# PSUM split into two four-bank pools, with the FFN down projection accumulating onto a residual seeded by the scalar engine

A Trainium2 kernel in Tile, reviewed for correctness before it was run.

## The reference

~~~python
import jax, jax.numpy as jnp
from jax import lax
import numpy as np
D_MODEL = 2048
BATCH = 1
SEQ = 256
DEPTH = 1
CHUNK = 64
N_MEM = 256
HG_WIDTH = D_MODEL // 2
HG_KDIM = 128
HG_HEADS = HG_WIDTH // HG_KDIM
HG_VDIM = HG_WIDTH // HG_HEADS
LRU_WIDTH = D_MODEL // 2
LRU_BLOCKS = 8
LRU_BLOCK = LRU_WIDTH // LRU_BLOCKS
CONV_WIDTH = 4
LRU_C = 8.0
XA_HEADS = 4
XA_HEAD_DIM = D_MODEL // XA_HEADS
D_FF = 256 * ((8 * D_MODEL // 3 + 255) // 256)
N_BRANCH = 2
IN_COLS = 4 * HG_WIDTH + 2 * LRU_WIDTH + N_BRANCH * D_MODEL
EPS = 1e-6
kernel_name = 'hybrid_hgrn2_rglru_gated_merge_macaron'
def rms_norm(x, g):
    xf = x.astype(jnp.float32)
    y = xf * lax.rsqrt(jnp.mean(xf * xf, axis=-1, keepdims=True) + EPS)
    return (y * g.astype(jnp.float32)).astype(x.dtype)
def swiglu(h, w_up, w_down):
    gate, up = jnp.split(h @ w_up, 2, axis=-1)
    return (jax.nn.silu(gate) * up) @ w_down
def hgrn2_chunked(q, f_logit, v, lb):
    B, S, H, K = q.shape
    V = v.shape[-1]
    nc = S // CHUNK
    qf = jax.nn.silu(q.astype(jnp.float32))
    f = lb + (1.0 - lb) * jax.nn.sigmoid(f_logit.astype(jnp.float32))
    log_f = jnp.log(f)
    k = 1.0 - f
    vf = v.astype(jnp.float32)
    def to_chunks(t):
        return t.reshape(B, nc, CHUNK, H, t.shape[-1]).transpose(1, 0, 3, 2, 4)
    tri = jnp.tril(jnp.ones((CHUNK, CHUNK), dtype=bool))
    def step(state, inp):
        qc, kc, vc, gc = inp
        b = jnp.cumsum(gc, axis=2)
        o_inter = jnp.einsum('bhtk,bhkv->bhtv', qc * jnp.exp(b), state)
        rel = b[:, :, :, None, :] - b[:, :, None, :, :]
        decay = jnp.where(tri[None, None, :, :, None], jnp.exp(jnp.minimum(rel, 0.0)), 0.0)
        scores = jnp.einsum('bhtk,bhsk,bhtsk->bhts', qc, kc, decay)
        o_intra = jnp.einsum('bhts,bhsv->bhtv', scores, vc)
        b_last = b[:, :, -1, :]
        k_dec = kc * jnp.exp(b_last[:, :, None, :] - b)
        state = jnp.exp(b_last)[..., None] * state + jnp.einsum('bhsk,bhsv->bhkv', k_dec, vc)
        return state, o_inter + o_intra
    state0 = jnp.zeros((B, H, K, V), jnp.float32)
    _, o = lax.scan(step, state0, (to_chunks(qf), to_chunks(k), to_chunks(vf), to_chunks(log_f)))
    return o.transpose(1, 0, 3, 2, 4).reshape(B, S, H, V)
def rglru_branch(xb, gate, conv_w, conv_b, wa, ba, wx, bx, lam):
    B, S, W = xb.shape
    xp = jnp.pad(xb, ((0, 0), (CONV_WIDTH - 1, 0), (0, 0)))
    xc = conv_b
    for j in range(CONV_WIDTH):
        xc = xc + xp[:, CONV_WIDTH - 1 - j:CONV_WIDTH - 1 - j + S, :] * conv_w[j]
    blocks = xc.reshape(B, S, LRU_BLOCKS, LRU_BLOCK)
    r = jax.nn.sigmoid((jnp.einsum('bsnh,nhk->bsnk', blocks, wa).reshape(B, S, W) + ba).astype(jnp.float32))
    i = jax.nn.sigmoid((jnp.einsum('bsnh,nhk->bsnk', blocks, wx).reshape(B, S, W) + bx).astype(jnp.float32))
    log_a = LRU_C * r * jax.nn.log_sigmoid(lam.astype(jnp.float32))
    a = jnp.exp(log_a)
    mult = jnp.sqrt(-jnp.expm1(2.0 * log_a))
    mult = jnp.where((jnp.arange(S) == 0)[None, :, None], 1.0, mult)
    u = xc.astype(jnp.float32) * i * mult
    def combine(c1, c2):
        a1, b1 = c1
        a2, b2 = c2
        return (a1 * a2, a2 * b1 + b2)
    _, h = lax.associative_scan(combine, (a, u), axis=1)
    return (h * jax.nn.gelu(gate.astype(jnp.float32))).astype(xb.dtype)
def cross_attention(h, m, wq, wkv, wo):
    B, S, D = h.shape
    M = m.shape[1]
    q = (h @ wq).reshape(B, S, XA_HEADS, XA_HEAD_DIM)
    k, v = jnp.split(m @ wkv, 2, axis=-1)
    k = k.reshape(B, M, XA_HEADS, XA_HEAD_DIM)
    v = v.reshape(B, M, XA_HEADS, XA_HEAD_DIM)
    s = jnp.einsum('bshd,bmhd->bhsm', q, k).astype(jnp.float32) * (XA_HEAD_DIM ** -0.5)
    p = jax.nn.softmax(s, axis=-1).astype(v.dtype)
    o = jnp.einsum('bhsm,bmhd->bshd', p, v).reshape(B, S, D)
    return o @ wo
def setup_inputs(seed: int = 0) -> dict:
    key = jax.random.key(seed)
    ks = jax.random.split(key, 32)
    f32 = jnp.float32
    def nrm(k, shape, fan_in):
        return jax.random.normal(k, shape, f32) * (fan_in ** -0.5)
    def gain(k, shape):
        return 1.0 + 0.05 * jax.random.normal(k, shape, f32)
    def bias(k, shape):
        return 0.01 * jax.random.normal(k, shape, f32)
    u = jax.random.uniform(ks[16], (DEPTH, LRU_WIDTH), f32, minval=0.9, maxval=0.999)
    p = u ** (1.0 / LRU_C)
    lam = jnp.log(p) - jnp.log1p(-p)
    return {
        'x': jax.random.normal(ks[0], (BATCH, SEQ, D_MODEL), f32),
        'mem': jax.random.normal(ks[1], (BATCH, N_MEM, D_MODEL), f32),
        'ffn1_norm': gain(ks[2], (DEPTH, D_MODEL)),
        'ffn1_w_up': nrm(ks[3], (DEPTH, D_MODEL, 2 * D_FF), D_MODEL),
        'ffn1_w_down': nrm(ks[4], (DEPTH, D_FF, D_MODEL), D_FF),
        'mix_norm': gain(ks[5], (DEPTH, D_MODEL)),
        'w_in': nrm(ks[6], (DEPTH, D_MODEL, IN_COLS), D_MODEL),
        'b_gate': bias(ks[7], (DEPTH, N_BRANCH, D_MODEL)),
        'hgrn_lb_logits': 0.5 * jax.random.normal(ks[8], (DEPTH + 1, HG_WIDTH), f32),
        'hgrn_norm': gain(ks[9], (DEPTH, HG_WIDTH)),
        'conv_w': 0.5 * jax.random.normal(ks[10], (DEPTH, CONV_WIDTH, LRU_WIDTH), f32),
        'conv_b': bias(ks[11], (DEPTH, LRU_WIDTH)),
        'lru_wa': nrm(ks[12], (DEPTH, LRU_BLOCKS, LRU_BLOCK, LRU_BLOCK), LRU_BLOCK),
        'lru_ba': bias(ks[13], (DEPTH, LRU_WIDTH)),
        'lru_wx': nrm(ks[14], (DEPTH, LRU_BLOCKS, LRU_BLOCK, LRU_BLOCK), LRU_BLOCK),
        'lru_bx': bias(ks[15], (DEPTH, LRU_WIDTH)),
        'lru_lambda': lam,
        'w_branch_a': nrm(ks[17], (DEPTH, HG_WIDTH, D_MODEL), HG_WIDTH),
        'w_branch_b': nrm(ks[18], (DEPTH, LRU_WIDTH, D_MODEL), LRU_WIDTH),
        'w_out': nrm(ks[19], (DEPTH, D_MODEL, D_MODEL), D_MODEL),
        'xattn_norm': gain(ks[20], (DEPTH, D_MODEL)),
        'mem_norm': gain(ks[21], (DEPTH, D_MODEL)),
        'xattn_wq': nrm(ks[22], (DEPTH, D_MODEL, D_MODEL), D_MODEL),
        'xattn_wkv': nrm(ks[23], (DEPTH, D_MODEL, 2 * D_MODEL), D_MODEL),
        'xattn_wo': nrm(ks[24], (DEPTH, D_MODEL, D_MODEL), D_MODEL),
        'ffn2_norm': gain(ks[25], (DEPTH, D_MODEL)),
        'ffn2_w_up': nrm(ks[26], (DEPTH, D_MODEL, 2 * D_FF), D_MODEL),
        'ffn2_w_down': nrm(ks[27], (DEPTH, D_FF, D_MODEL), D_FF),
        'final_norm': gain(ks[28], (D_MODEL,)),
    }
def reference(x, mem, ffn1_norm, ffn1_w_up, ffn1_w_down, mix_norm, w_in, b_gate,
              hgrn_lb_logits, hgrn_norm, conv_w, conv_b, lru_wa, lru_ba, lru_wx, lru_bx,
              lru_lambda, w_branch_a, w_branch_b, w_out, xattn_norm, mem_norm, xattn_wq,
              xattn_wkv, xattn_wo, ffn2_norm, ffn2_w_up, ffn2_w_down, final_norm):
    B, S, D = x.shape
    lb_table = jnp.cumsum(jax.nn.softmax(hgrn_lb_logits.astype(jnp.float32), axis=0), axis=0)
    splits = [HG_WIDTH, 2 * HG_WIDTH, 3 * HG_WIDTH, 4 * HG_WIDTH,
              4 * HG_WIDTH + LRU_WIDTH, 4 * HG_WIDTH + 2 * LRU_WIDTH]
    for l in range(DEPTH):
        x = x + 0.5 * swiglu(rms_norm(x, ffn1_norm[l]), ffn1_w_up[l], ffn1_w_down[l])
        h = rms_norm(x, mix_norm[l])
        proj = h @ w_in[l]
        q_a, f_a, i_a, g_a, x_b, gate_b, gates = jnp.split(proj, splits, axis=-1)
        lb = lb_table[l].reshape(HG_HEADS, HG_KDIM)
        o_a = hgrn2_chunked(q_a.reshape(B, S, HG_HEADS, HG_KDIM),
                            f_a.reshape(B, S, HG_HEADS, HG_KDIM),
                            i_a.reshape(B, S, HG_HEADS, HG_VDIM), lb)
        o_a = rms_norm(o_a, hgrn_norm[l].reshape(HG_HEADS, HG_VDIM))
        y_a = (o_a.reshape(B, S, HG_WIDTH) * jax.nn.silu(g_a.astype(jnp.float32))).astype(x.dtype)
        y_b = rglru_branch(x_b, gate_b, conv_w[l], conv_b[l], lru_wa[l], lru_ba[l],
                           lru_wx[l], lru_bx[l], lru_lambda[l])
        g = jax.nn.sigmoid(gates.reshape(B, S, N_BRANCH, D) + b_gate[l])
        merged = g[:, :, 0, :] * (y_a @ w_branch_a[l]) + g[:, :, 1, :] * (y_b @ w_branch_b[l])
        x = x + merged @ w_out[l]
        x = x + cross_attention(rms_norm(x, xattn_norm[l]), rms_norm(mem, mem_norm[l]),
                                xattn_wq[l], xattn_wkv[l], xattn_wo[l])
        x = x + 0.5 * swiglu(rms_norm(x, ffn2_norm[l]), ffn2_w_up[l], ffn2_w_down[l])
    return rms_norm(x, final_norm)
_drawn_inputs = setup_inputs
def setup_inputs(seed=0):
    import zlib
    import numpy as np
    out = dict(_drawn_inputs(seed))
    spreads = {}
    factors = {'b_gate': 8.0,
     'hgrn_lb_logits': 3.172,
     'hgrn_norm': 3.807,
     'conv_b': 4.334,
     'lru_ba': 22.843,
     'lru_bx': 8.0,
     'xattn_norm': 8.0,
     'mem_norm': 8.0,
     'ffn2_norm': 2.937}
    for name, (base, spread) in spreads.items():
        noise = np.random.default_rng([zlib.crc32(name.encode()), seed]).standard_normal(out[name].shape)
        drawn = base * np.exp(spread * noise) if base else spread * noise
        out[name] = __import__('jax').numpy.asarray(drawn.astype(out[name].dtype))
    for name, factor in factors.items():
        out[name] = (out[name] * factor).astype(out[name].dtype)
    return out
~~~

## The kernel before

This version passed the check below.

Parts that the change does not touch are left out, as marked.

~~~python
from contextlib import ExitStack, contextmanager
from itertools import count
import concourse.bass as bass
import concourse.tile as tile
from concourse import mybir
from concourse._compat import with_exitstack
F32 = mybir.dt.float32
F32R = mybir.dt.float32r
ACT = mybir.ActivationFunctionType
ALU = mybir.AluOpType
P = 128
T = 256
D = 2048
KT = D // P
DFF = 5632
FT = DFF // P
NG = DFF // 512
EPS = 1e-6
HEADS = 4
HD = D // HEADS
LEVELS = [1, 2, 4, 8, 16, 32, 64]
BACC = {"dynamic_dma_scratch_size": 1024}
VEC = {}
# ... lines 24 to 32 left out
NVEC = _at
PAD = 16
def ffn_order():
    out, down = [("plain", 0, p) for p in range(8)], [("down", 0, 1, c, 0) for c in range(4)]
    for g in range(1, NG):
        if g < 3:
            out += [(("mixed", "fast")[p % 2], g, p) for p in (0, 1, 2, 3, 5, 4, 7, 6)]
        else:
            out += [("mixed" if p in (0, 6) else "fast", g, p) for p in (1, 3, 0, 4, 2, 6, 5, 7)]
        if g > 2 and g % 2:
            down = [("down", g - 2, 2, c, b) for c in range(4) for b in (g - 2, g - 1)]
        n = 2 if g < 3 else 4
        out, down = out + down[:n], down[n:]
    return out + [("down", NG - 2, 2, c, b) for c in range(4) for b in (NG - 2, NG - 1)]
@with_exitstack
def block_kernel(ctx: ExitStack, tc: tile.TileContext, xT, xin, memT, vec, gfin, bgate, lruw, wu1, wd1, win, wv,
                 wg, wab, wout, wq, wk, wvm, wo, wu2, wd2, out_):
    nc = tc.nc
    pe, dve, act, sp = nc.tensor, nc.vector, nc.scalar, nc.sync
    def pool(name, bufs, **kw):
        return ctx.enter_context(tc.tile_pool(name=name, bufs=bufs, **kw))
    const = pool("const", 1)
    rawp = pool("raw", 3)
    hp = pool("h", 3)
    lp = pool("l", 3)
    slots = pool("slots", 24)
    small = pool("small", 2)
    psum = pool("psum", 8, space=bass.MemoryType.PSUM)
    scoped = {}
    @contextmanager
    def scope(**pools):
        with ExitStack() as inner:
            for name, bufs in pools.items():
                scoped[name] = inner.enter_context(tc.tile_pool(name=name, bufs=bufs, reuse_waits="tile"))
            yield
            scoped.clear()
    def slot(dt=F32, name="slot"):
        return slots.tile([P, 1024], dt, name=name, tag="slot")
    def t1(name="t1"):
        return scoped["tmp"].tile([P, T], F32, name=name, tag="t1")
    def bank(name="acc"):
        return psum.tile([P, 512], F32, name=name, tag="acc")
    vt = const.tile([P, NVEC], F32, name="vt")
    small_n = VEC["ident"][0]
    act.dma_start(vt[:, :small_n], vec[:, :small_n])
    def col(name, i=0, n=1):
        a = VEC[name][0] + i
        return vt[:, a:a + n]
    ones = const.tile([P, P], F32, name="ones")
    dve.memset(ones, 1.0)
    warm = bank("warm")
    for _ in range(16):
        pe.matmul(warm[:, :P], ones, ones, start=True, stop=True)
    eps = const.tile([P, 1], F32, name="eps")
    act.activation(eps, ones[:, :1], ACT.Copy, scale=EPS)
    xt = [const.tile([P, 4 * T], F32, name=f"x{q}") for q in range(4)]
    x = [xt[k // 4][:, (k % 4) * T:(k % 4 + 1) * T] for k in range(KT)]
    ident = col("ident", 0, P)
    done = {}
    def split(h, l, raw):
        done["high"] = act.activation(h, raw, ACT.Copy).ins
        dve.tensor_tensor(out=l, in0=raw, in1=h.bitcast(F32), op=ALU.subtract)
    def split_tiles():
        return hp.tile([P, 2048], F32R, name="h", tag="h"), lp.tile([P, 2048], F32R, name="l", tag="l")
    plan, ahead = [], []
    orders = dict.fromkeys(("ffn1", "ffn2"), ffn_order())
    def plan_ffn(name, wu, wd):
        for e in orders[name]:
            src = wd[e[4], e[3]] if e[0] == "down" else wu[e[1], e[2]]
            kind = "fast" if e[0] == "fast" else "added" if e[0] == "mixed" and e[1:] > (3, 0) else "plain"
            plan.append(((name,) + e, src, kind))
    def plan_columns(name, w, which):
        plan.extend(((name, i), w[i], "plain") for i in which)
# ... lines 106 to 113 left out
    for hf in range(2):
        for base in (24, 32):
            plan_columns("in", win, range(base + hf * 4, base + hf * 4 + 4))
    for name, w, n in (("gate", wg, 8), ("ab", wab, 8), ("out", wout, 4)):
        for g in range(n):
            plan_rows(name, w, g)
# ... lines 120 to 128 left out
    def weights(*key):
        while plan and len(ahead) < 2:
            i = next(planned)
            k, src, kind = plan.pop(0)
            if i == 0:
                in_turn.enter_context(tc.manual_schedule(engines={sp.engine, act.engine, dve.engine}))
            if i < len(head):
                head[i]()
            if plan and plan[0][2] == "added":
                begun.append(begin_added(plan[0][1]))
            ahead.append((k, prepare(src, kind, 4 if i < 4 else 1)))
            if i in rest:
                rest[i]()
# ... lines 142 to 147 left out
    def begin_added(src):
        raw = rawp.tile([P, 2048], F32, name="raw", tag="raw")
        l = lp.tile([P, 2048], F32R, name="l", tag="l")
        sp.dma_start(raw, src)
        act.activation(l, raw, ACT.Copy, scale=-1.0)
        nc.gpsimd.dma_start(l, raw, accum_op=ALU.add)
        return raw, l
    def prepare(src, kind, cuts=1):
        if kind == "added":
            raw, l = begun.pop(0)
            h = hp.tile([P, 2048], F32R, name="h", tag="h")
            done["high"] = act.activation(h, raw, ACT.Copy).ins
            return h, l
        raw = rawp.tile([P, 2048], F32, name="raw", tag="raw")
# ... lines 162 to 169 left out
        td = scoped["td"].tile([P, 2048], F32, name="td", tag="td")
        two = [v[:, a:a + 1024].rearrange("p (i n) -> p i n", i=2) for v, a in ((td, 0), (raw, 512))]
        dve.tensor_tensor(out=two[0], in0=raw[:, None, :512].broadcast_to([P, 2, 512]), in1=two[1], op=ALU.subtract)
        dve.tensor_tensor(out=td[:, 1024:1536], in0=raw[:, 1024:1536], in1=td[:, :512], op=ALU.subtract)
        dve.tensor_tensor(out=td[:, 1536:], in0=raw[:, 1536:], in1=td[:, 1024:1536], op=ALU.subtract)
        h, l = split_tiles()
        split(h[:, 512:], l[:, 512:], raw[:, 512:])
        th = hp.tile([P, 2048], F32R, name="h", tag="h")
        tl = scoped["tl"].tile([P, 2048], F32R, name="tl", tag="tl")
        for a in (0, 1024):
            split(th[:, a:a + 1024], tl[:, a:a + 1024], td[:, a:a + 1024])
        return (h, l), (th, tl)
    def product(xs, w, late=()):
        acc = bank()
        h, l = w
        def high(ks):
            for k in ks:
                pe.matmul(acc, h[:, k * P:(k + 1) * P], xs[k], start=k == 0, stop=False)
        def low(ks):
            for k in ks:
                done["product"] = pe.matmul(acc[:, :T], l[:, k * P:(k + 1) * P], xs[k][:, :T], start=False,
                                            stop=k == KT - 1).ins
        high(range(KT - 4))
        was_late = bool(late)
        if was_late:
            flush(late)
            low(range(KT - 4))
        high(range(KT - 4, KT))
        low(range(KT - 4 if was_late else 0, KT))
        return acc
    def rows_product(accs, xs, w, k0, first, last):
        terms = [(xs[k0 + j], t, j) for j in range(4) for t in range(2)]
        h, l = ([v[:, j * 512:(j + 1) * 512] for j in range(4)] for v in w)
        for x, t, j in terms:
            pe.matmul(accs[t], x[:, t * P:][:, :P], h[j], start=first and j == 0, stop=False)
            pe.matmul(accs[t], x[:, T + t * P:][:, :P], h[j], start=False, stop=False)
        for x, t, j in terms:
            done["product"] = pe.matmul(accs[t], x[:, t * P:][:, :P], l[j], start=False, stop=last and j == 3).ins
    def flush(late):
        while late:
            late.pop(0)()
    def summed(acc, out=None, by=None):
        lo = t1("lo")
        act.activation(lo, acc[:, T:], ACT.Copy)
        out = t1("sum") if out is None else out
        dve.tensor_tensor(out=out, in0=acc[:, :T], in1=lo, op=ALU.add)
        if by is not None:
            dve.tensor_tensor(out=out, in0=out, in1=by, op=ALU.mult)
        return out
    class Operands:
        def __init__(self):
            self.tiles = []
            self.cur = None
        def new(self):
            if len(self.tiles) % 2 == 0:
                self.cur = slot(F32R, "ops")
            t = self.cur[:, (len(self.tiles) % 2) * 512:][:, :512]
            self.tiles.append(t)
            return t
        def add(self, src, gain=None):
            t = self.new()
            if gain is None:
                act.activation(t[:, :T], src, ACT.Copy)
                dve.tensor_tensor(out=t[:, T:], in0=src, in1=t[:, :T].bitcast(F32), op=ALU.subtract)
            else:
                act.activation(t[:, :T], src, ACT.Copy, scale=gain)
                dve.scalar_tensor_tensor(out=t[:, T:], in0=src, scalar=gain, in1=t[:, :T].bitcast(F32),
                                         op0=ALU.mult, op1=ALU.subtract)
            return t
        def add_two(self, acc):
# ... lines 240 to 242 left out
            av = acc.rearrange("p (z c) -> p z c", z=2)
            act.activation(ov[:, :, 0], av, ACT.Copy)
            dve.tensor_tensor(out=ov[:, :, 1], in0=av, in1=ov[:, :, 0].bitcast(F32), op=ALU.subtract)
    class Squares:
        def __init__(self):
            self.ss = None
        def add(self, src):
            if self.ss is None:
                self.ss = small.tile([P, T], F32, name="ss", tag="ss")
# ... lines 252 to 256 left out
        def rstd(self):
# ... lines 258 to 261 left out
            r = small.tile([P, T], F32, name="rstd", tag="rstd", bufs=3)
            dve.reciprocal(out=r, in_=std)
            return r
        def rstd_tokens(self):
# ... lines 266 to 268 left out
            std = small.tile([P, 2], F32, name="stdt", tag="stdt")
            act.activation(std, acc[:, :2], ACT.Sqrt, bias=eps, scale=1.0 / D)
            r = small.tile([P, 2], F32, name="rtok", tag="rtok")
            dve.reciprocal(out=r, in_=std)
            return r
    FFN_POOLS = dict(td=1, tl=1, ev=1, hd=1)
    class TokenSquares:
        def __init__(self):
            self.ss = small.tile([P, 8 + PAD], F32, name="sst", tag="sst")[:, :8]
        def add(self, c, ts=range(2)):
            for t in ts:
                name = "hd" if "hd" in scoped else "tmp2"
                junk = scoped[name].tile([P, 512], F32, name="junk", tag=name)
                act.activation(junk, xt[c][:, t * 512:(t + 1) * 512], ACT.Square,
                               accum_out=self.ss[:, t * 4 + c:t * 4 + c + 1])
        def rstd_tokens(self, ts=range(2)):
            std = small.tile([P, 2], F32, name="stdt", tag="stdt")
            r = small.tile([P, 3], F32, name="rtok", tag="rtok")
# ... lines 287 to 293 left out
    def root_ready(x):
        root = small.tile([P, 1], F32, name="root", tag="root")
        act.activation(root, x[:, :1], ACT.Abs)
        act.activation(root, root, ACT.Sqrt)
    def by_feature(r):
# ... lines 299 to 304 left out
        o = small.tile([P, T], F32, name="rstd", tag="rstd", bufs=3)
# ... lines 306 to 317 left out
    BOTH = [2, 4]
# ... lines 319 to 353 left out
    def three(products):
        for acc, (ah, al), (bh, bl), start, _ in products:
            pe.matmul(acc, ah, bh, start=start, stop=False)
            pe.matmul(acc, al, bh, start=False, stop=False)
        for acc, (ah, al), (bh, bl), _, stop in products:
            pe.matmul(acc, ah, bl, start=False, stop=stop)
    def part(pair, i, n):
        return [v[:, i * n:(i + 1) * n] for v in pair]
    PRODUCTS = {
# ... lines 363 to 366 left out
    def ffn(name, pairs, sq, then, begin=(), sums=(), rstds=()):
        order = orders[name]
        uses = {}
        for e in order:
            if e[0] != "down":
                for i, (_, _, n) in enumerate(PRODUCTS[e[0]]):
                    uses.setdefault((e[1], n), []).append((e[2], i))
        hids, accs = {}, {}
        late = []
        rstd = None
        def activate(sg, gate, up, t):
            act.activation(sg, gate, ACT.Silu, scale=rstd[:, t:t + 1])
            dve.scalar_tensor_tensor(out=sg, in0=up, scalar=rstd[:, t:t + 1], in1=sg, op0=ALU.mult, op1=ALU.mult)
        def turn(g, hid):
            for y in range(2):
                acc = bank()
                for z in range(2):
                    for t in range(2):
                        pe.transpose(acc[:, z * T + t * P:][:, :P], hid[t][:, (2 * y + z) * P:][:, :P], ident)
                o = slot(F32R, "hidop")
                ov = o.rearrange("p (z s c) -> p z s c", z=2, s=2)
                av = acc.rearrange("p (z c) -> p z c", z=2)
                act.activation(ov[:, :, 0], av, ACT.Copy)
                dve.tensor_tensor(out=ov[:, :, 1], in0=av, in1=ov[:, :, 0].bitcast(F32), op=ALU.subtract)
                hids[2 * g + y] = o
        def tick():
            for i in range(len(late)):
                n, f = late.pop(0)
                if n > 1:
                    late.append((n - 1, f))
                else:
                    f()
        for at, e in enumerate(order):
            w = weights(name, *e)
            kind = e[0]
            following = order[at + 1][0] if at + 1 < len(order) else None
            if kind != "down":
                g, p = e[1:]
                fast = kind == "fast"
                products = []
                for i, (a, b, n) in enumerate(PRODUCTS[kind]):
                    u = uses[g, n]
                    if u[0] == (p, i):
                        accs[n] = bank()
                    own, less = pairs[p]
                    products.append((accs[n], part(own, a, P) if a >= 0 else part(less, -1 - a, P), part(w[b // 4] if fast else w, b % 4, 512),
                                     u[0] == (p, i), u[-1] == (p, i)))
                three(products)
                last = at + 1 == len(order) or order[at + 1][1] != g or following == "down"
                ends = kind != "plain" and uses[g, 0][-1][0] == p
                if ends or last:
                    if ends or kind == "plain":
                        ev = scoped["ev"].tile([P, 2048], F32, name="ev", tag="ev")
                        e0, e1, e2, e3 = (ev[:, i * 512:(i + 1) * 512] for i in range(4))
                        if rstds:
                            rstd = rstds[0]
                        if rstd is None:
                            with tc.issue_after(done["high"]):
                                rstd = sq.rstd_tokens()
                if ends:
                    act.activation(e0, accs[0], ACT.Copy)
                    dve.tensor_tensor(out=e1, in0=accs[5], in1=e0, op=ALU.add)
                    dve.tensor_tensor(out=e2, in0=accs[4], in1=e1, op=ALU.add)
                if last:
                    if kind == "plain":
                        activate(e0, accs[0], accs[1], 0)
                        activate(e3, accs[3], accs[2], 1)
                    else:
                        for o, n, x in ((e0, 1, e0), (e1, 3, e1), (e1, 2, e1)):
                            dve.tensor_tensor(out=o, in0=accs[n], in1=x, op=ALU.add)
                        activate(e0, e0, e1, 0)
                        for o, n, x in ((e3, 6, e2), (e2, 3, e2)):
                            dve.tensor_tensor(out=o, in0=accs[n], in1=x, op=ALU.add)
                        activate(e3, e3, e2, 1)
                    late.append((4 if g else 2, lambda g=g, hid=(e0, e3): turn(g, hid)))
            else:
                first, n, c, block = e[1:]
                if block == first:
                    accs["down"] = [bank(), bank()]
                for t in range(2):
                    products = []
                    for k in range(4):
                        a = hids[2 * block + k // 2][:, k % 2 * 512:][:, :512]
                        products.append((accs["down"][t], (a[:, t * P:][:, :P], a[:, T + t * P:][:, :P]),
                                         part(w, k, 512), block == first and k == 0, block == first + n - 1 and k == 3))
                    three(products)
                    if block == first + n - 1:
                        o = xt[c][:, t * 512:(t + 1) * 512]
                        done["residual"] = dve.scalar_tensor_tensor(out=o, in0=accs["down"][t], scalar=0.5, in1=o,
                                                                    op0=ALU.mult, op1=ALU.add).ins
                        if block == NG - 1:
                            then(c, t)
            if sums and not begin:
                sums.pop(0)()
            flush(begin)
            tick()
    pairs1, sq1 = [], TokenSquares()
    xq, sums1 = {}, []
    def head_x(p):
        q = p // 2
        if p % 2 == 0:
            xq[q] = slot(name="xf"), slot(name="xg"), []
# ... lines 469 to 472 left out
        if p % 2:
            sums1.append(sums)
        pairs1.append(out[-1])
    def head_residual(i):
        for c in (2 * i, 2 * i + 1):
            for t in range(2):
                sp.dma_start(xt[c][:, t * 512:(t + 1) * 512], xin[t * P:(t + 1) * P, c * 512:(c + 1) * 512])
            sq1.add(c)
        if i:
# ... lines 482 to 486 left out
    def head_rstd():
        rstd1.append(sq1.rstd_tokens())
        act.activation(rstd1[0][:, 2:], rstd1[0][:, :1], ACT.Silu)
    for q, i in enumerate((3, 6, 7, 9)):
# ... lines 491 to 494 left out
    par = const.tile([P, 96], F32, name="par")
    lb, oml, c8, nc8 = (par[:, i * 8:(i + 1) * 8] for i in range(4))
    w = [par[:, 32 + i * 8:40 + i * 8] for i in range(8)]
    def parameters():
# ... lines 499 to 508 left out
        act.activation(w[3], lam, ACT.Abs)
        act.activation(w[3], w[3], ACT.Exp, scale=-1.0)
        dve.tensor_scalar(out=w[4], in0=w[3], scalar1=2.0, scalar2=None, op0=ALU.add)
        dve.reciprocal(out=w[4], in_=w[4])
        dve.tensor_tensor(out=w[4], in0=w[3], in1=w[4], op=ALU.mult)
        dve.tensor_tensor(out=w[5], in0=w[4], in1=w[4], op=ALU.mult)
        dve.tensor_scalar(out=w[6], in0=w[5], scalar1=1.0 / 19, scalar2=None, op0=ALU.mult)
        for k in range(8, 0, -1):
            dve.scalar_tensor_tensor(out=w[6], in0=w[6], scalar=1.0 / (2 * k + 1), in1=w[5],
# ... lines 518 to 525 left out
    def to_mix(c, t):
# ... lines 527 to 529 left out
        if c == 0:
            with tc.issue_after(done["residual"]):
                parameters()
        if c == 2:
            root_ready(xt[c])
        if c < 3:
            normed(xs2, c, "mix_norm")
        else:
            late2.append(lambda: normed(xs2, c, "mix_norm"))
    with scope(**FFN_POOLS):
        ffn("ffn1", pairs1, sq1, to_mix, rstds=rstd1)
# ... lines 541 to 544 left out
    def pump(n):
        while n > 0 and side:
            try:
                with tc.issue_after(done["product"]):
                    n -= n if next(side[0]) else 1
            except StopIteration:
                side.pop(0)
    def heads(t):
        return t.rearrange("p (h t) -> p h t", h=4)
    Q, F, G, XB, GB = ({} for _ in range(5))
    v = [scoped["extra"].tile([P, 1024], F32, name=f"v{t}", tag="extra") for t in range(2)]
    rs = {}
    def proj(i):
        acc = product(xs, weights("in", i), late2)
        if not rs:
            rs["t"] = sq2.rstd_tokens()
            rs["f"] = by_feature(rs["t"])
# ... lines 562 to 574 left out
        s = summed(proj(8 + i), by=rs["f"])
        o = heads(F[hf])[:, h]
        act.activation(s, s, ACT.Sigmoid)
        dve.tensor_scalar(out=o, in0=s, scalar1=oml[:, i:i + 1], scalar2=lb[:, i:i + 1], op0=ALU.mult, op1=ALU.add)
    def unit_plain(to, base, i):
        hf, h = divmod(i, 4)
        if h == 0:
            to[hf] = slot(name="plain")
        summed(proj(base + i), out=heads(to[hf])[:, h], by=rs["f"])
    vacc = {}
    def unit_v(g, kq):
        if kq == 0:
            vacc[g] = [bank(), bank()]
        rows_product(vacc[g], xs, weights("v", g, kq), 4 * kq, kq == 0, kq == 3)
        if kq == 3:
            for t in range(2):
                act.activation(v[t][:, g * 512:(g + 1) * 512], vacc[g][t], ACT.Copy, scale=rs["t"][:, t:t + 1])
    gates = {}
    def unit_gate(g, kq):
        if kq == 0:
            vacc["gate", g] = [bank(), bank()]
            if g % 2 == 0:
                vacc["bias"] = slot(name="bgate")
                sp.dma_start(vacc["bias"], bgate[:, g * 512:(g + 2) * 512])
        accs = vacc["gate", g]
        rows_product(accs, xs, weights("gate", g, kq), 4 * kq, kq == 0, kq == 3)
        if kq == 3:
            o = gates[g] = slot(name="gate")
            for t in range(2):
                dve.scalar_tensor_tensor(out=o[:, t * 512:(t + 1) * 512], in0=accs[t], scalar=rs["t"][:, t:t + 1],
                                         in1=vacc["bias"][:, g % 2 * 512:][:, :512], op0=ALU.mult, op1=ALU.add)
            act.activation(o, o, ACT.Sigmoid)
    Y = {}
    def hgrn(hf):
        q, f = Q[hf], F[hf]
        kk = slot(name="k")
        dve.tensor_scalar(out=kk, in0=f, scalar1=-1.0, scalar2=1.0, op0=ALU.mult, op1=ALU.add)
        yield True
        S = scoped["scores"].tile([P, 3 * 512], F32, name="S", tag="S")
        Sv = S.rearrange("p (g h t) -> p g h t", g=3, h=4)
        qv, kv = heads(q), heads(kk)
        for g in range(2):
            acc = bank()
            for h in range(4):
                pe.matmul(acc[:, h * P:(h + 1) * P], kv[:, h, g * P:(g + 1) * P], qv[:, h, g * P:(g + 1) * P],
                          start=True, stop=True)
            dve.tensor_tensor(out=Sv[:, g], in0=acc.rearrange("p (h t) -> p h t", h=4),
                              in1=ident[:, None, :].broadcast_to([P, 4, P]), op=ALU.mult)
            yield
        dve.tensor_tensor(out=q, in0=q, in1=f, op=ALU.mult)
        yield True
        tots = slot(name="tots")
        tot, at = f, 0
        for li, n in enumerate(LEVELS):
            acc = bank()
            if n >= 32:
                for g in range(2):
                    for h in range(4):
                        i = g * 4 + h
                        for a in range(0, P, 2 * n):
                            s = g * P + a
                            pe.matmul(acc[a:a + n, i * n:(i + 1) * n], kv[:, h, s:s + n], qv[:, h, s + n:s + 2 * n],
                                      start=True, stop=True)
                for a in range(0, P, 2 * n):
                    act.activation(S[a:a + n, :1024].rearrange("p (i t) -> p i t", t=P)[:, :, a + n:a + 2 * n],
                                   acc[a:a + n, :8 * n].rearrange("p (i n) -> p i n", n=n), ACT.Copy)
                yield
            for g in range(2 if n < 32 else 0):
                for h in range(4):
                    i = g * 4 + h
                    r = qv[:, h, g * P:(g + 1) * P].rearrange("p (j two n) -> p j two n", two=2, n=n)[:, :, 1]
                    pe.matmul(acc[:, i * 64:(i + 1) * 64], kv[:, h, g * P:(g + 1) * P], r, start=True, stop=True)
            if n < 32:
                part = scoped["tmp2"].tile([P, 512], F32, name="part", tag="part")
                dve.tensor_tensor(out=part.rearrange("p (i t) -> p i t", i=8),
                                  in0=acc.rearrange("p (i t) -> p i t", i=8),
                                  in1=col("masks", li * 64, 64)[:, None, :].broadcast_to([P, 8, 64]), op=ALU.mult)
                yield
                to = S[:, :1024].rearrange("p (i two n) -> p i two n", two=2, n=n)[:, :, 1]
                dve.tensor_tensor(out=to, in0=to, in1=part.rearrange("p (i n) -> p i n", n=n), op=ALU.add)
                yield
            pairs = tot.rearrange("p (j two) -> p j two", two=2)
# ... lines 657 to 671 left out
        for pair in range(2):
# ... lines 673 to 687 left out
            std = scoped["tmp2"].tile([P, 512], F32, name="ostd", tag="part")
# ... lines 689 to 699 left out
    def lru(hf):
# ... lines 701 to 720 left out
        for n in range(4):
            b = hf * 4 + n
            act.activation(heads(a)[:, n], heads(r)[:, n], ACT.Exp, scale=c8[:, b:b + 1])
            act.activation(heads(r)[:, n], heads(r)[:, n], ACT.Tanh, scale=nc8[:, b:b + 1])
        m = slot(name="m")
        act.activation(m, a, ACT.Square)
# ... lines 727 to 743 left out
    for hf in range(2):
# ... lines 745 to 747 left out
        units += [lambda i=i: unit_silu(G, 16, i) for i in range(hf * 4, hf * 4 + 4)]
        units += [lambda hf=hf: side.append(hgrn(hf)) or True]
    for hf in range(2):
        units += [lambda i=i: unit_plain(XB, 24, i) for i in range(hf * 4, hf * 4 + 4)]
        units += [lambda i=i: unit_plain(GB, 32, i) for i in range(hf * 4, hf * 4 + 4)]
        units += [lambda hf=hf: side.append(lru(hf)) or True]
    for g in range(8):
        if g == 6:
            units += [lambda: side.append(branch_a()) or True]
        units += [lambda g=g, kq=kq: unit_gate(g, kq) for kq in range(4)]
    ys = Operands()
# ... lines 759 to 762 left out
    for u in units:
        if not u():
            pump(2)
    pump(1 << 30)
# ... lines 767 to 770 left out
    def merge(c, accs):
        m = slot(name="merge")
        for t in range(2):
            o = m[:, t * 512:(t + 1) * 512]
            g = [gates[2 * c + b][:, t * 512:(t + 1) * 512] for b in range(2)]
            dve.tensor_tensor(out=o, in0=accs[0][t], in1=g[0], op=ALU.mult)
            dve.tensor_tensor(out=g[1], in0=accs[1][t], in1=g[1], op=ALU.mult)
            dve.tensor_tensor(out=o, in0=o, in1=g[1], op=ALU.add)
        def turn():
            for acc in turned(m):
                merged.add_two(acc)
        late.append(turn)
    accs = []
    for g in range(8):
        accs.append([bank(), bank()])
        for kq in range(2):
            rows_product(accs[-1], ys.tiles[8 * (g % 2):], weights("ab", g, kq), 4 * kq, kq == 0, kq == 1)
            flush(late)
        if g % 2:
            merge(g // 2, accs)
            accs = []
    def to_residual(c, accs):
        for t in range(2):
            o = xt[c][:, t * 512:(t + 1) * 512]
            dve.tensor_tensor(out=o, in0=accs[t], in1=o, op=ALU.add)
    xs3, sq3 = Operands(), TokenSquares()
    for c in range(4):
        accs = [bank(), bank()]
        for kq in range(4):
            rows_product(accs, merged.tiles, weights("out", c, kq), 4 * kq, kq == 0, kq == 3)
            flush(late)
        to_residual(c, accs)
        if c == 2:
            root_ready(xt[c])
        sq3.add(c)
        late.append(lambda c=c: normed(xs3, c, "xattn_norm"))
    qs = Operands()
    ms, sqm = Operands(), Squares()
    for m in range(KT):
        acc = product(xs3.tiles, weights("q", m), late)
        if m == 0:
            rstd = by_feature(sq3.rstd_tokens())
            dve.tensor_scalar(out=rstd, in0=rstd, scalar1=HD ** -0.5, scalar2=None, op0=ALU.mult)
        qs.add(summed(acc, by=rstd))
        for i in range(2 * m, 2 * m + 2) if m < 4 else (m + 4,) if m < 12 else ():
            if i % 4 == 0:
                mt = slot(name="mem")
# ... lines 818 to 820 left out
            sqm.add(mk)
    ks = Operands()
    for m in range(KT):
        acc = product(ms.tiles, weights("k", m))
        if m == 0:
            rmem, rmtok = sqm.rstd(), sqm.rstd_tokens()
        ks.add(summed(acc, by=rmem))
    probs = {}
    def scores(h):
        p = slot(name="p")
        pv = p.rearrange("p (t m) -> p t m", t=4)
        for t in range(2):
            acc = bank()
            for j in range(4):
                d = h * 4 + j
                a, b = t * P, T + t * P
                pe.matmul(acc, qs.tiles[d][:, a:a + P], ks.tiles[d], start=(j == 0), stop=False)
                pe.matmul(acc[:, :T], qs.tiles[d][:, b:b + P], ks.tiles[d][:, :T], start=False, stop=(j == 3))
            s = summed(acc, out=pv[:, t])
            st = small.tile([P, 4], F32, name="st", tag="st", bufs=4)
            dve.tensor_reduce(out=st[:, 0:1], in_=s, axis=mybir.AxisListType.X, op=ALU.max)
            dve.tensor_scalar(out=st[:, 1:2], in0=st[:, 0:1], scalar1=-1.0, scalar2=None, op0=ALU.mult)
            act.activation(s, s, ACT.Exp, bias=st[:, 1:2], accum_out=st[:, 2:3])
            dve.reciprocal(out=st[:, 3:4], in_=st[:, 2:3])
            dve.tensor_scalar(out=s, in0=s, scalar1=st[:, 3:4], scalar2=None, op0=ALU.mult)
            yield
        acc = bank()
        for mt in range(2):
            for t in range(2):
                pe.transpose(acc[:, mt * T + t * P:][:, :P], pv[:, t, mt * P:(mt + 1) * P], ident)
        ps = slot(F32R, "ps")
        psv = ps.rearrange("p (m t) -> p m t", m=2)
        av = acc.rearrange("p (m t) -> p m t", m=2)
        act.activation(psv[:, :, :T], av, ACT.Copy)
        dve.tensor_tensor(out=psv[:, :, T:], in0=av, in1=psv[:, :, :T].bitcast(F32), op=ALU.subtract)
        probs[h] = ps
        yield
    side += [scores(h) for h in range(HEADS)]
    vs = {}
    for g in range(4):
        accs = [bank(), bank()]
        for kq in range(4):
            rows_product(accs, ms.tiles, weights("mv", g, kq), 4 * kq, kq == 0, kq == 3)
            pump(1)
        for t in range(2):
            s = slot(F32R, "vs")
            f = scoped["tmp2"].tile([P, 512], F32, name="vf", tag="part")
            act.activation(f, accs[t], ACT.Copy, scale=rmtok[:, t:t + 1])
            act.activation(s[:, :512], f, ACT.Copy)
            dve.tensor_tensor(out=s[:, 512:], in0=f, in1=s[:, :512].bitcast(F32), op=ALU.subtract)
            vs[g, t] = s
    pump(1 << 30)
    os = Operands()
    for h in range(HEADS):
        for j in range(4):
            acc = bank()
            for t in range(2):
                ps = probs[h][:, t * 512:(t + 1) * 512]
                s = vs[h, t]
                pe.matmul(acc, s[:, j * P:(j + 1) * P], ps, start=(t == 0), stop=False)
                pe.matmul(acc[:, :T], s[:, 512 + j * P:512 + (j + 1) * P], ps[:, :T], start=False, stop=(t == 1))
            os.add(summed(acc))
    pairs2, sums2, sq4 = [], [], TokenSquares()
    def to_ffn(c):
        out = []
        sums2.append(operand_pairs(turned(xt[c]), "ffn2_norm", c, slot(name="xg"), out))
        pairs2.extend(out)
        if c < 2:
            sums2.pop(0)()
    for c in range(4):
        accs = [bank(), bank()]
        for kq in range(4):
            rows_product(accs, os.tiles, weights("o", c, kq), 4 * kq, kq == 0, kq == 3)
            flush(late)
        to_residual(c, accs)
        sq4.add(c)
        late.append(lambda c=c: to_ffn(c))
    middle.close()
    sq5 = TokenSquares()
    gains = []
    def to_out(c, t):
        if c % 2 == t == 0:
            gains.append(slot(name="gfin"))
            sp.dma_start(gains[-1], gfin[:, c * 512:c * 512 + 1024])
        g = gains[c // 2][:, c % 2 * 512:][:, :512]
        sq5.add(c, [t])
        y = [xt[i][:, t * 512:(t + 1) * 512] for i in range(4)]
        if c < 3:
            dve.tensor_tensor(out=y[c], in0=y[c], in1=g, op=ALU.mult)
        if c == 2 and t:
            root_ready(y[c])
        if c == 3:
            r = sq5.rstd_tokens([t])[:, t:t + 1]
            dve.scalar_tensor_tensor(out=y[3], in0=y[3], scalar=r, in1=g, op0=ALU.mult, op1=ALU.mult)
            act.activation(y[0], y[0], ACT.Copy, scale=r)
            dve.tensor_scalar(out=y[2], in0=y[2], scalar1=r, scalar2=None, op0=ALU.mult)
            act.activation(y[1], y[1], ACT.Copy, scale=r)
            for i, q in ((3, sp), (0, act), (2, sp), (1, act)):
                q.dma_start(out_[t * P:(t + 1) * P, i * 512:(i + 1) * 512], y[i])
    with scope(**FFN_POOLS):
        ffn("ffn2", pairs2, sq4, to_out, late, sums2)
def _layout(inputs):
# ... lines 923 to 931 left out
    def up(w):
        w = w.reshape(8, 2, P, 2, NG, 512)[:, :, :, ::-1]
        return np.ascontiguousarray(w.transpose(4, 0, 2, 1, 3, 5)).reshape(NG, 8, P, 2048)
    def down(w):
        w = w.reshape(NG, 4, P, 4, 512)
        return np.ascontiguousarray(w.transpose(0, 3, 2, 1, 4)).reshape(NG, 4, P, 2048)
    def by_turns(u, v):
        return np.ascontiguousarray(np.stack([t.reshape(-1, 4, 512) for t in (u, v)], axis=2)).reshape(-1, 2 * D)
# ... lines 940 to 976 left out
def kernel(**inputs):
# ... lines 978 to 982 left out
    args = [
        nc.dram_tensor(n, t.shape, mybir.dt.from_np(t.dtype), kind="ExternalInput").ap() for n, t in arrays.items()
    ]
    args.append(nc.dram_tensor("out", (T, D), F32, kind="ExternalOutput").ap())
# ... lines 987 to 993 left out
~~~

## The change

The change moves part of the residual addition off the vector engine. Before most down-projection blocks, the scalar engine writes 2·x into the accumulator, the matmuls add onto it with `start=False`, and a scalar-engine copy at scale 0.5 writes the residual back. Since accumulation needs the PSUM written-bits set, four banks go into a pool `whole` that only ever receives full 512-column groups, and the warm-up matmuls write each of them at least once. Partial-width work such as transposes and small scores stays in the four banks of `psum`.

~~~diff
--- before.py
+++ after.py
@@ -56,9 +56,10 @@
     hp = pool("h", 3)
     lp = pool("l", 3)
     slots = pool("slots", 24)
     small = pool("small", 2)
-    psum = pool("psum", 8, space=bass.MemoryType.PSUM)
+    psum = pool("psum", 4, space=bass.MemoryType.PSUM)
+    whole = pool("whole", 4, space=bass.MemoryType.PSUM)
     scoped = {}
     @contextmanager
     def scope(**pools):
         with ExitStack() as inner:
@@ -71,19 +72,22 @@
     def t1(name="t1"):
         return scoped["tmp"].tile([P, T], F32, name=name, tag="t1")
     def bank(name="acc"):
         return psum.tile([P, 512], F32, name=name, tag="acc")
+    def wide_bank(name="acc"):
+        return whole.tile([P, 512], F32, name=name, tag="whole")
     vt = const.tile([P, NVEC], F32, name="vt")
     small_n = VEC["ident"][0]
     act.dma_start(vt[:, :small_n], vec[:, :small_n])
     def col(name, i=0, n=1):
         a = VEC[name][0] + i
         return vt[:, a:a + n]
     ones = const.tile([P, P], F32, name="ones")
     dve.memset(ones, 1.0)
-    warm = bank("warm")
-    for _ in range(16):
-        pe.matmul(warm[:, :P], ones, ones, start=True, stop=True)
+    for n in (1, 1, 1, 3):
+        warm = wide_bank("warm")
+        for _ in range(n):
+            pe.matmul(warm, ones, ones[:, None, :].broadcast_to([P, 4, P]), start=True, stop=True)
     eps = const.tile([P, 1], F32, name="eps")
     act.activation(eps, ones[:, :1], ACT.Copy, scale=EPS)
     xt = [const.tile([P, 4 * T], F32, name=f"x{q}") for q in range(4)]
     x = [xt[k // 4][:, (k % 4) * T:(k % 4 + 1) * T] for k in range(KT)]
@@ -179,9 +183,9 @@
         for a in (0, 1024):
             split(th[:, a:a + 1024], tl[:, a:a + 1024], td[:, a:a + 1024])
         return (h, l), (th, tl)
     def product(xs, w, late=()):
-        acc = bank()
+        acc = wide_bank()
         h, l = w
         def high(ks):
             for k in ks:
                 pe.matmul(acc, h[:, k * P:(k + 1) * P], xs[k], start=k == 0, stop=False)
@@ -406,9 +410,9 @@
                 products = []
                 for i, (a, b, n) in enumerate(PRODUCTS[kind]):
                     u = uses[g, n]
                     if u[0] == (p, i):
-                        accs[n] = bank()
+                        accs[n] = bank() if n < 4 else wide_bank()
                     own, less = pairs[p]
                     products.append((accs[n], part(own, a, P) if a >= 0 else part(less, -1 - a, P), part(w[b // 4] if fast else w, b % 4, 512),
                                      u[0] == (p, i), u[-1] == (p, i)))
                 three(products)
@@ -440,21 +444,27 @@
                         activate(e3, e3, e2, 1)
                     late.append((4 if g else 2, lambda g=g, hid=(e0, e3): turn(g, hid)))
             else:
                 first, n, c, block = e[1:]
+                seeded = first < NG - 2
                 if block == first:
-                    accs["down"] = [bank(), bank()]
+                    accs["down"] = [wide_bank(), wide_bank()]
+                    for t in range(2 if seeded else 0):
+                        act.activation(accs["down"][t], xt[c][:, t * 512:(t + 1) * 512], ACT.Copy, scale=2.0)
                 for t in range(2):
                     products = []
                     for k in range(4):
                         a = hids[2 * block + k // 2][:, k % 2 * 512:][:, :512]
                         products.append((accs["down"][t], (a[:, t * P:][:, :P], a[:, T + t * P:][:, :P]),
-                                         part(w, k, 512), block == first and k == 0, block == first + n - 1 and k == 3))
+                                         part(w, k, 512), not seeded and block == first and k == 0, block == first + n - 1 and k == 3))
                     three(products)
                     if block == first + n - 1:
                         o = xt[c][:, t * 512:(t + 1) * 512]
-                        done["residual"] = dve.scalar_tensor_tensor(out=o, in0=accs["down"][t], scalar=0.5, in1=o,
-                                                                    op0=ALU.mult, op1=ALU.add).ins
+                        if seeded:
+                            act.activation(o, accs["down"][t], ACT.Copy, scale=0.5)
+                        else:
+                            done["residual"] = dve.scalar_tensor_tensor(out=o, in0=accs["down"][t], scalar=0.5, in1=o,
+                                                                        op0=ALU.mult, op1=ALU.add).ins
                         if block == NG - 1:
                             then(c, t)
             if sums and not begin:
                 sums.pop(0)()
@@ -583,17 +593,17 @@
         summed(proj(base + i), out=heads(to[hf])[:, h], by=rs["f"])
     vacc = {}
     def unit_v(g, kq):
         if kq == 0:
-            vacc[g] = [bank(), bank()]
+            vacc[g] = [wide_bank(), wide_bank()]
         rows_product(vacc[g], xs, weights("v", g, kq), 4 * kq, kq == 0, kq == 3)
         if kq == 3:
             for t in range(2):
                 act.activation(v[t][:, g * 512:(g + 1) * 512], vacc[g][t], ACT.Copy, scale=rs["t"][:, t:t + 1])
     gates = {}
     def unit_gate(g, kq):
         if kq == 0:
-            vacc["gate", g] = [bank(), bank()]
+            vacc["gate", g] = [wide_bank(), wide_bank()]
             if g % 2 == 0:
                 vacc["bias"] = slot(name="bgate")
                 sp.dma_start(vacc["bias"], bgate[:, g * 512:(g + 2) * 512])
         accs = vacc["gate", g]
@@ -781,9 +791,9 @@
                 merged.add_two(acc)
         late.append(turn)
     accs = []
     for g in range(8):
-        accs.append([bank(), bank()])
+        accs.append([(bank, wide_bank)[g % 2]() for _ in range(2)])
         for kq in range(2):
             rows_product(accs[-1], ys.tiles[8 * (g % 2):], weights("ab", g, kq), 4 * kq, kq == 0, kq == 1)
             flush(late)
         if g % 2:
@@ -794,9 +804,9 @@
             o = xt[c][:, t * 512:(t + 1) * 512]
             dve.tensor_tensor(out=o, in0=accs[t], in1=o, op=ALU.add)
     xs3, sq3 = Operands(), TokenSquares()
     for c in range(4):
-        accs = [bank(), bank()]
+        accs = [wide_bank(), wide_bank()]
         for kq in range(4):
             rows_product(accs, merged.tiles, weights("out", c, kq), 4 * kq, kq == 0, kq == 3)
             flush(late)
         to_residual(c, accs)
@@ -829,9 +839,9 @@
     def scores(h):
         p = slot(name="p")
         pv = p.rearrange("p (t m) -> p t m", t=4)
         for t in range(2):
-            acc = bank()
+            acc = wide_bank()
             for j in range(4):
                 d = h * 4 + j
                 a, b = t * P, T + t * P
                 pe.matmul(acc, qs.tiles[d][:, a:a + P], ks.tiles[d], start=(j == 0), stop=False)
@@ -857,9 +867,9 @@
         yield
     side += [scores(h) for h in range(HEADS)]
     vs = {}
     for g in range(4):
-        accs = [bank(), bank()]
+        accs = [wide_bank(), wide_bank()]
         for kq in range(4):
             rows_product(accs, ms.tiles, weights("mv", g, kq), 4 * kq, kq == 0, kq == 3)
             pump(1)
         for t in range(2):
@@ -872,9 +882,9 @@
     pump(1 << 30)
     os = Operands()
     for h in range(HEADS):
         for j in range(4):
-            acc = bank()
+            acc = wide_bank()
             for t in range(2):
                 ps = probs[h][:, t * 512:(t + 1) * 512]
                 s = vs[h, t]
                 pe.matmul(acc, s[:, j * P:(j + 1) * P], ps, start=(t == 0), stop=False)
@@ -887,9 +897,9 @@
         pairs2.extend(out)
         if c < 2:
             sums2.pop(0)()
     for c in range(4):
-        accs = [bank(), bank()]
+        accs = [wide_bank(), wide_bank()]
         for kq in range(4):
             rows_product(accs, os.tiles, weights("o", c, kq), 4 * kq, kq == 0, kq == 3)
             flush(late)
         to_residual(c, accs)
~~~

## The check

The check is the build for the chip, then a run in the instruction-level simulator with its race detector on. The run must end, and the outputs must be finite and agree with the reference within bounds. The ways it can end:

A. it passes
B. a data race: two accesses to the same memory (SBUF, PSUM or DRAM) that nothing orders, a PSUM bank conflict among them
C. a semaphore race: a wait that different increments can meet, or an increment or clear that is not ordered with a wait and can change what the wait sees
D. deadlock or hang: instructions wait on each other for ever, whether the build finds the cycle, the simulator stops, or the run times out
E. NaN or inf turns up in an output or on the way
F. wrong values: finite, but they differ from the reference by more than the check allows
G. a read of memory that was never written or still holds another tile's data, or an access out of bounds
H. the build refuses the kernel: no space, an operand or instruction that the hardware rules do not allow, or a check of the builder such as low-precision accumulation
I. the chip stops the program with an error

## The review, before the run

**Written-bits for the seed.** Per the Trainium skill's "PSUM — Partial Sum Buffer", scalar-engine writes do not change the written-bits, and a matmul without the start flag adds only where they are set. Apart from the warm-up tiles and the down pair, whose matmuls are just as wide, every visible `wide_bank()` user starts with a 512-column, 128-partition matmul: `product`, `rows_product`, accumulators 4–6, `scores` and the `os` loop. So a used bank keeps all its bits set. The warm loop asks for four tiles over four slots. That covers all four banks only if slots rotate, which no visible line guarantees. This is a secondary doubt.

**Seed ordering.** The scalar write, the `start=False` matmuls and the closing `act.activation(o, accs["down"][t], ACT.Copy, scale=0.5)` all touch one tile, so Tile orders them. The seed reads `xt[c]` after the previous block's write of it. The arithmetic 0.5·(2x + sum) matches the old form. `done["residual"]` is still set before `to_mix`, because the last blocks have `first == NG - 2` and are unseeded.

**Warm-up operand.** The rhs is `[P, 4, P]` against a 2-D output. The kernel that passed already gives matmul a 3-D rhs (`r` in `hgrn`), so the shape form is accepted.

**`whole`, live tiles.** A fast group holds accumulators 4, 5 and 6. Downs hold two at a time and come only after the group's sums. The peak is three of four.

**`psum`, live tiles.** This is the place that deserves the least trust. Accumulators 0–3 come from `accs[n] = bank() if n < 4 else wide_bank()`. `turn` also still calls `bank()`, twice in sequence, so it needs one free slot at a time. Before the change the peak was 7 + 1 = 8 of 8 banks.

When `turn` runs follows from `late.append((4 if g else 2, ...))` and `tick()`, which also counts the group's own entry. With 4, it fires after the third following entry:
- `turn(0)` fires after group 1's first entry, which is mixed. The separate `ends` test implies that mixed does not use product 0, so at most 3 + 1 = 4 slots are needed. This fits.
- `turn(1)` fires after two downs and group 2's first entry, also mixed. This fits.
- `turn(2)` fires after two downs (`n = 2 if g < 3`) and group 3's first entry. For `g >= 3` the order is `(1, 3, 0, 4, 2, 6, 5, 7)`, so that entry is `("fast", 3, 1)`.
- `turn(g)` for g ≥ 3 fires after the third of the following down entries, with no group accumulators live. This fits.

A fast entry has all seven products: the combination code reads accumulators 0–6, and the three raw and four `td` factors form the seven-product scheme. So `("fast", 3, 1)` takes all four `psum` slots, and `turn(2)` then asks for a fifth.

Reordering does not help. Tiles of one tag get their slots in code order, so `turn(2)` cannot go ahead of group 3's accumulators. Those are freed only by group 3's closing sums, which begin with `act.activation(e0, accs[0], ACT.Copy)` into a new `ev` tile. `FFN_POOLS` has `ev=1`. The old `ev` holds group 2's `hid=(e0, e3)`, which `turn(2)`'s transposes have yet to read.

The cycle is: the transpose needs a `psum` slot, the slot needs group 3's sums, the sums need the `ev` slot, and the `ev` slot needs the transpose. It closes whether or not the scalar and vector engines are still under `manual_schedule` there. The spare fourth `whole` bank cannot serve, since `turn` draws from the other pool. A split at `n < 3` would have made both pools fit at four.

**Elsewhere.** The visible `psum` users after the FFN are freed in sequence. Pairs in the `ab` loop take two from each pool.

Chances: A 7%, B 1%, C 1%, D 80%, E 1%, F 4%, G 1%, H 4%, I 1%.

Forecast: D

## The result

The version deadlocked.

~~~text
DeadlockException: Deadlock detected!
Tile acc_1640 (needed by I-1642, InstActivation from kernel.py::452) is waiting for a slot of tag 'whole' of pool 'whole' (bufs=4); all of that tag's slots are held by acc_1344, acc_1345, acc_1346, acc_1639.
Tile acc_1368 (needed by I-1369, InstMatmult from kernel.py::389) is waiting for a slot of tag 'acc' (without tag= or offset=, a tile's tag is its name) of pool 'psum' (bufs=4); all of that tag's slots are held by acc_1340, acc_1341, acc_1342, acc_1343.
Tile ev_1620 (needed by I-1621, InstActivation from kernel.py::431) is waiting for a slot of tag 'ev' (without tag= or offset=, a tile's tag is its name) of pool 'ev' (bufs=1); all of that tag's slots are held by ev_1199.
Tile h_1700 (needed by I-1703, InstActivation from kernel.py::97) is waiting for a slot of tag 'h' (without tag= or offset=, a tile's tag is its name) of pool 'h' (bufs=3); all of that tag's slots are held by h_1594, h_1634, h_1668.
Tile raw_1796 (needed by I-1797, InstDMACopy from kernel.py::173) is waiting for a slot of tag 'raw' (without tag= or offset=, a tile's tag is its name) of pool 'raw' (bufs=3); all of that tag's slots are held by raw_1699, raw_1749, raw_1791.
If the tiles on a line above must be live at the same time, raise bufs= for their tag or give some of them another tag.
  line 997, in kernel: with tile.TileContext(nc) as tc:
~~~

## Why

The split of PSUM into two pools of four left `turn` without a bank of its own when a fast entry opens all of accumulators 0–3. The lines are `psum = pool("psum", 4, ...)`, `accs[n] = bank() if n < 4 else wide_bank()`, and the unchanged `acc = bank()` in `turn`.

**Where the message points.** Counting lines from the diff's hunk headers:
- Line 389 is `pe.transpose(...)` in `turn`.
- Line 431 is `act.activation(e0, accs[0], ACT.Copy)`.
- Line 452 is the new seed write.

**Which trip.** Tiles and instructions appear to share one counter. The four holders in `psum` are `acc_1340` to `acc_1343`, and `acc_1344` to `acc_1346` sit in `whole`: seven accumulators in a row. Seven products in `three` make 7 × 3 = 21 matmuls, which fills 1347 to 1367. `acc_1368` and I-1369 come next.

So one entry opened all seven accumulators and the `tick()` after it ran `turn`. Only `turn(2)` meets this:
- Its count of 4 falls on group 2's closing entry, on two downs, and on `("fast", 3, 1)`.
- Groups 1 and 2 open with a mixed entry.
- From group 3 on, four downs follow each group, so `turn` fires among them.

**The cycle, in code order.** There are four steps:
1. Group 2's closing code writes `ev_1199`.
2. `("fast", 3, 1)` takes all four `psum` slots.
3. `turn(2)` asks for `acc_1368` to transpose `hid`, which lies in `ev_1199`.
4. Group 3's closing code asks for `ev_1620` and reads accumulators 0–3.

The transpose in step 3 waits for a `psum` slot, which only step 4 frees. Step 4 waits for the single `ev` slot (`ev=1`), which is free only once `turn(2)` has read `ev_1199`. Before the change, 7 + 1 tiles fitted in eight banks.

**The other lines of the message.** `acc_1639` and `acc_1640` are the next down's pair, later in code order than group 3's closing sums. `acc_1639` already has the slot beside `acc_1344` to `acc_1346`, and `acc_1640` wants one that those stuck sums would free. Nothing in the cycle waits for them, so this line is a consequence. `h_1700` and `raw_1796` come later still in code order and read as a backlog of weight tiles, though part of `prepare` is left out.

**Repair (not run).** Write `accs[n] = bank() if n < 3 else wide_bank()`. Then, where `turn(2)` runs, `psum` has to hold 0, 1, 2 and one `turn` tile, four of four. `whole` holds at most 3, 4, 5, 6, four of four. The next down's pair waits until the sums free them, and the sums do not need that pair. Accumulator 3 is written at full 512-column width, so the rule for `whole` stands. This removes the excess demand of this cycle and does not merely hide the report.

Moving `turn` to `wide_bank()` would be a poor repair. If each of its four 128-column transposes carries the start flag, the bank is left with written-bits on the last one's columns alone, while the seed needs all of them.

The seed, the warm-up loop and the other moves to `wide_bank()` are not in the cycle.

**Not settled.** The matmul order does not appear to be part of the cycle. The 21 matmuls of group 3's last entry fit 1599 to 1619, just before `ev_1620`, and `h_1594` fits the next down's weights, prepared one entry ahead. The `h` slots are held by `h_1594` and later tiles, so group 3's own `h` tiles had been released and the matmuls that read them were scheduled past the stuck transpose. In `ffn2`, `flush(begin)` runs `turned(xt[3])` while plain group 0, which uses accumulators 0–3, is open; the body of `turned` is left out, so whether `psum` runs short there too, before or after the repair, is open. Whether the seeded values, the warm-up's coverage of all four banks, and the rest of the check hold is also open.

## On a chip

No program reaches a chip: the exception is raised at `with tile.TileContext(nc) as tc:`, while the kernel is being built. This rests on the tool message, and no run shows what a chip would do.

## The review in hindsight

The review was right in both letter and mechanism. The deciding step was to count `psum` alone at the moment `turn` fires. It walked the counter from `late.append((4 if g else 2, ...))` through `ffn_order` to `("fast", 3, 1)`, found 4 + 1 tiles for four slots, and then closed the cycle through `ev=1`. The message names those tiles, and the 21 numbers between `acc_1346` and `acc_1368` support its inference that a fast entry has seven products.

One step was loose: "Downs hold two at a time and come only after the group's sums. The peak is three of four." That holds in code order only. The message shows `acc_1639` in the fourth `whole` slot and `acc_1640` waiting, while the sums had not started. A seed needs only `xt[c]` and a slot, so it can run ahead. Three plus two is five tiles asked for against four slots. Here that is harmless, because the sums do not wait for the seeds.

## What to carry to other kernels

When one pool is split in two, recount the peak for each new pool at every point where deferred work runs; the old total says nothing about either half. Follow the deferral counter to the exact trip, and include the callers that were left on the old pool. Then check whether the tiles holding the slots are freed by code that itself waits, through a single-buffered tile, for that deferred work.
